# Two transformer layers, the second with differential attention and routed experts

A Trainium2 kernel in raw Bass, and a series of changes to it. Each change is traced through the code, then its result is given.

The kernel runs two layers over 256 tokens: mixed attention and a dense feed-forward, then differential attention and eight routed experts with up to three spare passes. Each engine has its own instruction stream, and only semaphores order the streams against each other. SP streams weights through a seven-slot `ring`, PE writes matmuls and transposes into the eight banks of `ps`, and ACT and DVE read those banks and hand results back through SBUF. The expert part loops over i; for each i PE gathers tokens, runs seven chunks of gate, up and down, and scatters into banks 0 to 3, which DVE adds to `h`. Waits in the loop compare running counts such as `scatter_read`, `xg_ready` and `gate_done` with expressions in i.

## The inputs

The reference program's inputs, by name, type and shape:

~~~text
x: float32 [1, 256, 1024]
positions: int32 [1, 256]
ev_norm_mix: float32 [1, 1024]
ev_w_in: float32 [1, 1024, 1952]
ev_g_cq: float32 [1, 256]
ev_g_ckv: float32 [1, 128]
ev_w_uq: float32 [1, 256, 8, 96]
ev_w_ukv: float32 [1, 128, 8, 128]
ev_a_qnorm: float32 [1, 96]
ev_a_knorm: float32 [1, 96]
ev_b_qnorm: float32 [1, 64]
ev_b_knorm: float32 [1, 64]
ev_b_rel_bias: float32 [1, 8, 257]
ev_w_out: float32 [1, 1024, 1024]
ev_norm_ff: float32 [1, 1024]
ev_ff_gate: float32 [1, 1024, 2752]
ev_ff_up: float32 [1, 1024, 2752]
ev_ff_down: float32 [1, 2752, 1024]
od_norm_mix: float32 [1, 1024]
od_w_qkv: float32 [1, 1024, 3072]
od_c_qnorm: float32 [1, 64]
od_c_knorm: float32 [1, 64]
od_lam_q1: float32 [1, 64]
od_lam_k1: float32 [1, 64]
od_lam_q2: float32 [1, 64]
od_lam_k2: float32 [1, 64]
od_c_subnorm: float32 [1, 128]
od_w_out: float32 [1, 1024, 1024]
od_norm_ff: float32 [1, 1024]
od_router: float32 [1, 1024, 8]
od_ex_gate: float32 [1, 8, 1024, 3584]
od_ex_up: float32 [1, 8, 1024, 3584]
od_ex_down: float32 [1, 8, 3584, 1024]
~~~

## The kernel

This version passes the check below. Parts that the changes do not touch are left out, as marked.

~~~python
import math
from contextlib import ExitStack
import numpy as np
import concourse.bass as bass
from concourse import mybir
F32 = mybir.dt.float32
I32 = mybir.dt.int32
ALU = mybir.AluOpType
ACT = mybir.ActivationFunctionType
AX = mybir.AxisListType
P = 128
D = 1024
T = 256
TT = T // P
DC = D // P
CHUNK = 64
EPS = 1e-6
NEG = -1e30
A_HEADS, A_NOPE, A_ROPE, A_V, A_QL, A_KVL = 8, 64, 32, 64, 256, 128
A_QK = A_NOPE + A_ROPE
B_HEADS, B_DH, B_CLIP = 8, 64, 128
EVEN_IN = A_QL + A_KVL + A_ROPE + 3 * B_HEADS * B_DH
O_CKV = A_QL
O_KR = O_CKV + A_KVL
O_BQ = O_KR + A_ROPE
O_BK = O_BQ + B_HEADS * B_DH
O_BV = O_BK + B_HEADS * B_DH
C_HEADS, C_DH, C_ROPE = 8, 64, 16
C_MIX = C_HEADS * 2 * C_DH
C_GROUPS = 2 * C_HEADS
FF = 2752
E = 8
FE = 3584
N = 512
RING = 7
SLOT = 4096
FCH = -(-FF // N)
FK = -(-FF // P)
ECH = FE // N
SPARE = 3
ITEMS = E + SPARE
FAR = 1024.0
G_MIX0, G_FF0, G_MIX1, G_FF1 = 0, 8, 16, 24
G_C = 32
G_AQ, G_AK, G_BQ, G_BK, G_CQ, G_CK, G_SUB = 35, 36, 37, 38, 39, 40, 41
G_ROWS = 42
FREQ = np.concatenate([
    np.float32(1.0) / (np.float32(theta) ** (np.arange(0, dim, 2, dtype=np.float32) / np.float32(dim)))
    for dim, theta in ((A_ROPE, 10000.0), (C_ROPE, 500000.0))]).astype(np.float32)
NF_A = A_ROPE // 2
NF_C = C_ROPE // 2
NF = NF_A + NF_C
# ... lines 53 to 55 left out
ROUND = 1.5 * 2 ** 23
PI_BELOW = 3.1415925
LAM_INIT = 0.8 - 0.6 * math.exp(-0.3 * 1)
def weight_stream():
    s = [("in", j) for j in range(-(-EVEN_IN // N))] + [("up_a", 0)]
    s += [("out0", 0), ("out0", 1)]
    for j in range(FCH):
        s += [("gate", j), ("up", j)]
    s += [("down", j) for j in range(-(-FK // 4))]
    s += [("qkv", j) for j in range(3 * C_MIX // N)]
    s += [("out1", 0), ("out1", 1)]
    return s
def expert_stream():
    s = []
    for j in range(ECH):
        s += [("gate", j), ("up", j)]
        if j >= 2:
            s.append(("down", j - 2))
    return s + [("down", ECH - 2), ("down", ECH - 1)]
STREAM = weight_stream()
FIRST_RING = 5
EXPERT = expert_stream()
assert len(EXPERT) % RING == 0 and (len(STREAM) - FIRST_RING) % RING == 0
def slot_of(n):
    return n if n < FIRST_RING else (n - FIRST_RING) % RING
def uses(n):
    return sum((2 if STREAM[m][0] == "up_a" else 1) for m in range(n + 1) if slot_of(m) == slot_of(n))
AT = {item: n for n, item in enumerate(STREAM)}
SLOT_USES = [max(uses(n) for n in range(len(STREAM)) if slot_of(n) == s) for s in range(RING)]
def trunk(nc, w, out):
    with ExitStack() as ctx:
        ctx.enter_context(nc.allow_non_contiguous_dma(reason="short gain, position and router loads"))
        def sb(name, shape, dt=F32):
            return ctx.enter_context(nc.sbuf_tensor(name, shape, dt))
        def sem(name):
            return ctx.enter_context(nc.semaphore(name))
# ... lines 92 to 131 left out
        WORK = 15168
        work = sb("work", [P, WORK])
        def carve(base, at, *dims):
            n = math.prod(dims)
            assert at + n <= base.shape[1]
            v = base[:, at:at + n]
            names = "abc"[:len(dims)]
            if len(dims) == 1:
                return v
            return v.rearrange(f"p ({' '.join(names)}) -> p {' '.join(names)}",
                               **{k: d for k, d in zip(names[1:], dims[1:])})
# ... lines 143 to 168 left out
        pt1 = carve(work, 13312, 2, 384)
        hT0 = carve(work, 0, FK, T)
        sil = carve(work, 5632, 2, N)
        prod = carve(work, 6656, 2, N)
# ... lines 173 to 178 left out
        ps = ctx.enter_context(nc.psum_tensor("ps", [P, 8, N], F32))
        rel_scratch = nc.dram_tensor("rel_scratch", (B_HEADS, 384), F32, kind="Internal").ap()
# ... lines 181 to 236 left out
        diff_done = sem("diff_done")
        p_psum = sem("p_psum")
        p_turned = sem("p_turned")
        pv_done = sem("pv_done")
        y_ready = sem("y_ready")
        yT_psum = sem("yT_psum")
        yT_ready = sem("yT_ready")
        out_psum = sem("out_psum")
        h_ready = sem("h_ready")
        lam_sums = sem("lam_sums")
        lam_exps = sem("lam_exps")
        o_normed = sem("o_normed")
        o_squared = sem("o_squared")
        o_roots = sem("o_roots")
        ff_gate_done = sem("ff_gate_done")
        ff_up_done = sem("ff_up_done")
        ff_silu = sem("ff_silu")
        ff_prod = sem("ff_prod")
        ff_turned = sem("ff_turned")
        ff_hT = sem("ff_hT")
        ff_down_used = sem("ff_down_used")
        ff_down_psum = sem("ff_down_psum")
        logits_psum = sem("logits_psum")
        gate_diff = sem("gate_diff")
        gate_exp = sem("gate_exp")
        chosen_ready = sem("chosen_ready")
        rank_psum = sem("rank_psum")
        routed = sem("routed")
        sel_ready = sem("sel_ready")
        wselT_psum = sem("wselT_psum")
        wselT_ready = sem("wselT_ready")
        gather_psum = sem("gather_psum")
        xg_ready = sem("xg_ready")
        gate_done = sem("gate_done")
        up_done = sem("up_done")
        down_done = sem("down_done")
        silu_done = sem("silu_done")
        prod_done = sem("prod_done")
        turn_done = sem("turn_done")
        hT_ready = sem("hT_ready")
        y_act = sem("y_act")
        y_vec = sem("y_vec")
        scatter_psum = sem("scatter_psum")
        scatter_read = sem("scatter_read")
        h_final = sem("h_final")
        stored = sem("stored")
        n_gains = 17
        n_rows = 10
        IN_J = -(-EVEN_IN // N)
        QKV_J = 3 * C_MIX // N
        def cols(j, total):
            return j * N, min(N, total - j * N)
        def blocks(bank, n=4):
            return ps[:, bank, 0:n * P].rearrange("p (a b) -> p a b", b=P)
        def gains(first, n, width):
            return gcol[:, first:first + n].unsqueeze(2).to_broadcast([P, n, width])
        block = ctx.enter_context(nc.Block())
        @block.sync
        def _(sp):
            sp.dma_start(h[:, :, :], w["x"][0].rearrange("(t p) d -> p t d", p=P)).then_inc(x_landed, 16)
            def slot_free(n):
                if n < FIRST_RING:
                    return
                before = [m for m in range(n) if slot_of(m) == slot_of(n)]
                if not before:
                    sp.wait_ge(pv_done, A_HEADS + B_HEADS)
                    return
                kind, j = STREAM[before[-1]]
                if kind == "in":
                    sp.wait_ge(proj_psum[0], 2 * j + 2)
                elif kind == "up_a":
                    sp.wait_ge(up_psum, 8)
                elif kind == "out0":
                    sp.wait_ge(out_psum, 4)
                elif kind == "gate":
                    sp.wait_ge(ff_gate_done, 2 * j + 2)
                elif kind == "up":
                    sp.wait_ge(ff_up_done, 2 * j + 2)
                elif kind == "down" and j == FK // 4:
                    sp.wait_ge(ff_down_psum, 4)
                elif kind == "down":
                    sp.wait_ge(ff_down_used, j + 1)
                elif kind == "qkv":
                    sp.wait_ge(proj_psum[1], 2 * j + 2)
                else:
                    sp.wait_ge(out_psum, 8)
            for n, (kind, j) in enumerate(STREAM):
                slot_free(n)
                s = slot_of(n)
                if kind in ("in", "gate", "up", "qkv"):
                    src, total = {"in": (w_in, EVEN_IN), "gate": (ff_gate, FF), "up": (ff_up, FF),
                                  "qkv": (w_qkv, 3 * C_MIX)}[kind]
                    a, m = cols(j, total)
                    sp.dma_start(carve(ring[:, s, :], 0, DC, m), src[:, :, a:a + m]).then_inc(landed[s], 16)
                elif kind == "up_a":
                    sp.dma_start(carve(ring[:, s, :], 0, 2, A_HEADS * A_QK), w_uq).then_inc(landed[s], 16)
                    sp.dma_start(ring[:, s, 2048:3072], w_ukv).then_inc(landed[s], 16)
                elif kind in ("out0", "out1"):
                    src = w_out0 if kind == "out0" else w_out1
                    sp.dma_start(carve(ring[:, s, :], 0, 4, D), src[:, 4 * j:4 * j + 4, :]).then_inc(landed[s], 16)
                else:
                    k0, k1 = 4 * j, min(4 * j + 4, FK)
                    whole = FF // P
                    if k1 <= whole:
                        sp.dma_start(carve(ring[:, s, :], 0, 4, D),
                                     ff_down[k0 * P:k1 * P, :].rearrange("(k p) n -> p k n", p=P)).then_inc(landed[s], 16)
                    else:
                        assert whole - k0 == 1
                        sp.dma_start(ring[:, s, 0:D], ff_down[k0 * P:whole * P, :]).then_inc(landed[s], 16)
                        sp.dma_start(ring[0:FF - whole * P, s, D:2 * D], ff_down[whole * P:FF, :]).then_inc(landed[s], 16)
            def load_expert(i, e, before_first):
                for q, (kind, j) in enumerate(EXPERT):
                    s = q % RING
                    used = {"gate": gate_done, "up": up_done, "down": down_done}
                    if q >= RING:
                        k, m = EXPERT[q - RING]
                        sp.wait_ge(used[k], i * ECH + m + 1)
                    elif before_first:
                        slot_free(len(STREAM) + q)
                    else:
                        k, m = EXPERT[q - RING + len(EXPERT)]
                        sp.wait_ge(used[k], i * ECH + m + 1 - ECH)
                    if kind == "down":
                        dst = carve(ring[:, s, :], 0, 4, D)
                        src = ex_down[bass.ds(e, 1), :, 4 * j:4 * j + 4, :] if not isinstance(e, int) else ex_down[e:e + 1, :, 4 * j:4 * j + 4, :]
                    else:
                        dst = carve(ring[:, s, :], 0, DC, N)
                        m = ex_gate if kind == "gate" else ex_up
                        src = m[bass.ds(e, 1), :, :, j * N:(j + 1) * N] if not isinstance(e, int) else m[e:e + 1, :, :, j * N:(j + 1) * N]
                    sp.dma_start(dst, src.rearrange("e p k n -> p (e k) n")).then_inc(landed[s], 16)
            load_expert(0, 0, True)
            with sp.Fori(1, E) as i:
                load_expert(i, i, False)
            sp.wait_ge(routed, 1)
            n_over = sp.value_load(over_i[0:1, SPARE:SPARE + 1], min_val=0, max_val=SPARE)
            for s in range(SPARE):
                with sp.If(n_over > s):
                    e = sp.value_load(over_i[0:1, s:s + 1], min_val=0, max_val=E - 1)
                    load_expert(E + s, e, False)
            sp.wait_ge(h_final, 1)
            sp.dma_start(out[0].rearrange("(t p) d -> p t d", p=P), h[:, :, :]).then_inc(stored, 16)
            sp.wait_ge(stored, 16)
        @block.gpsimd
        def _(pool):
# ... lines 381 to 398 left out
        def _(act):
            chain = [0]
            def link(ins):
                chain[0] += 1
                ins.then_inc(act_chain, 1)
                act.wait_ge(act_chain, chain[0])
# ... lines 405 to 427 left out
            def norm_roots(k):
                for t in range(TT):
                    if k == 0:
                        act.wait_ge(x_landed, 16)
                        act.wait_ge(consts_ready, n_consts)
                    else:
                        act.wait_ge(h_ready, 4 * k)
                    if k:
                        act.wait_ge(xT_psum, 4 * k)
                    link(act.activation(xs[:, t, :], h[:, t, :], ACT.Square, accum_out=ssq[:, 2 * k + t:2 * k + t + 1]))
                    act.activation(root[:, 2 * k + t:2 * k + t + 1], ssq[:, 2 * k + t:2 * k + t + 1], ACT.Sqrt,
                                   scale=1.0 / D, bias=eps[:, 0:1]).then_inc(root_ready, 1)
            def project(layer, u, total):
                for j in range(-(-total // N)):
                    a, m = cols(j, total)
                    act.wait_ge(proj_psum[layer], 2 * j + 1)
                    act.activation(u[:, 0, a:a + m], ps[:, 4 + 2 * (j % 2), 0:m], ACT.Copy).then_inc(proj_act[layer], 1)
            def turn_q(f, dst, rows, col):
                act.wait_ge(qk_psum, f + 1)
                act.activation(dst, blocks(f % 4)[0:rows], ACT.Copy, scale=gcol[0:rows, col:col + 1]).then_inc(q_turned, 1)
            def exponentials(u, unit, s):
                act.wait_ge(max_ready, unit + 1)
                act.activation(s[:, u % 8, 0:P], s[:, u % 8, 0:P], ACT.Exp,
                               bias=negmax[:, u, 0:1], accum_out=psum_l[:, u, 0:1])
                act.activation(s[:, u % 8, P:384], s[:, u % 8, P:384], ACT.Exp,
                               bias=negmax[:, u, 1:2], accum_out=psum_l[:, u, 1:2]).then_inc(exp_done, 1)
            def turn_p(head, pt):
                act.wait_ge(p_psum, head + 1)
                if head >= 2:
                    act.wait_ge(pv_done, head - 1)
                act.activation(pt[:, head % 2, :], ps[:, 2 + head % 2, 0:384], ACT.Copy).then_inc(p_turned, 1)
            def turn_y(layer):
                for f in range(4):
                    half, t = divmod(f, TT)
                    act.wait_ge(yT_psum, 4 * layer + f + 1)
                    scale = 1.0 if layer == 0 else gcol[:, G_SUB:G_SUB + 1]
                    act.activation(xT[:, 4 * half:4 * half + 4, t * P:(t + 1) * P], blocks(f), ACT.Copy,
                                   scale=scale).then_inc(yT_ready, 1)
# ... lines 466 to 503 left out
            FS = TT * FCH
# ... lines 505 to 545 left out
            def expert(i):
                act.wait_ge(wselT_psum, i + 1)
                act.activation(wselT, blocks(4, 2), ACT.Copy).then_inc(wselT_ready, 1)
                for j in range(ECH + 1):
                    if j < ECH:
                        act.wait_ge(gate_done, i * ECH + j + 1)
                        if j >= 2:
                            act.wait_ge(prod_done, i * ECH + j - 1)
                        act.activation(sil[:, j % 2, :], ps[:, 2 * (j % 2), :], ACT.Silu).then_inc(silu_done, 1)
                    if j >= 1:
                        act.wait_ge(turn_done, i * ECH + j)
                        if j >= 3:
                            act.wait_ge(down_done, i * ECH + j - 2)
                        act.activation(hT1[:, (j - 1) % 2, :, :], blocks(4 + (j - 1) % 2), ACT.Copy).then_inc(hT_ready, 1)
                act.wait_ge(down_done, i * ECH + ECH)
                act.activation(ysb[:, 0:N], ps[:, 6, :], ACT.Copy).then_inc(y_act, 1)
# ... lines 562 to 569 left out
        def _(dve):
            chain = [0]
            def link(ins):
                chain[0] += 1
                ins.then_inc(vec_chain, 1)
                dve.wait_ge(vec_chain, chain[0])
# ... lines 576 to 588 left out
            def turn_gains():
                dve.wait_ge(gains_turned, 1)
                dve.tensor_copy(gcol[:, :], ps[:, 7, 0:G_ROWS]).then_inc(gains_ready, 1)
                dve.wait_ge(gains_ready, 1)
                dve.tensor_scalar(gcol[:, G_SUB:G_SUB + 1], gcol[:, G_SUB:G_SUB + 1], 1.0 - LAM_INIT, None,
                                  ALU.mult).then_inc(gains_ready, 1)
            def project(layer, u, total):
                for j in range(-(-total // N)):
                    a, m = cols(j, total)
                    dve.wait_ge(proj_psum[layer], 2 * j + 2)
                    dve.tensor_copy(u[:, 1, a:a + m], ps[:, 5 + 2 * (j % 2), 0:m]).then_inc(proj_vec[layer], 1)
            def rotate(x1, x2, cos, sin, tmp):
                dve.tensor_tensor(tmp[0], x1, cos, ALU.mult)
                dve.tensor_tensor(tmp[1], x2, sin, ALU.mult)
                dve.tensor_tensor(tmp[2], x2, cos, ALU.mult)
                link(dve.tensor_tensor(tmp[3], x1, sin, ALU.mult))
                dve.tensor_tensor(x1, tmp[0], tmp[1], ALU.subtract)
                link(dve.tensor_tensor(x2, tmp[2], tmp[3], ALU.add))
            def turn_k(f, dst, rows, col):
                dve.wait_ge(qk_psum, f + 1)
                dve.tensor_scalar(dst, blocks(f % 4)[0:rows], gcol[0:rows, col:col + 1], None, ALU.mult).then_inc(k_turned, 1)
            def scores(u, unit, s, scale, added, slot_head):
                dve.wait_ge(scores_psum, unit + 1)
                if slot_head is not None:
                    dve.wait_ge(p_psum, slot_head + 1)
                dve.scalar_tensor_tensor(out=s[:, u % 8, :], in0=ps[:, unit % 2, 0:384], scalar=scale, in1=added,
                                         op0=ALU.mult, op1=ALU.add).then_inc(scores_read, 1)
                dve.wait_ge(scores_read, unit + 1)
                dve.tensor_reduce(negmax[:, u, 0:1], s[:, u % 8, 0:P], AX.X, ALU.max, negate=True)
                dve.tensor_reduce(negmax[:, u, 1:2], s[:, u % 8, P:384], AX.X, ALU.max, negate=True).then_inc(max_ready, 1)
            def add_out(count, banks, sem_psum, base):
                for n in range(4):
                    t, nn = divmod(n, 2)
                    dve.wait_ge(sem_psum, base + n + 1)
                    dve.tensor_tensor(h[:, t, nn * N:(nn + 1) * N], h[:, t, nn * N:(nn + 1) * N],
                                      ps[:, banks[n], :], ALU.add).then_inc(h_ready, 1)
            dve.wait_ge(rel_landed, 16)
            dve.tensor_copy(rel[:, 2 * B_CLIP + 1:384],
                            rel[:, 2 * B_CLIP:2 * B_CLIP + 1].to_broadcast([B_HEADS, 383 - 2 * B_CLIP])).then_inc(rel_extended, 1)
            dve.wait_ge(rows_landed, 16 * n_rows)
            dve.wait_ge(consts_ready, n_consts)
            dve.tensor_copy(slots_f[:, :], slots_i[:, :])
# ... lines 631 to 656 left out
            def reversed_keys(head, first, n):
                last = bias_rev[:, head, T - 1 - first:T - first]
                return bass.AP(last.tensor, last.offset, [[st, P], [-1, n]])
# ... lines 660 to 707 left out
            def tables(first, n, groups):
                return [trig[:, m, :, first:first + n].unsqueeze(2).to_broadcast([P, TT, groups, n]) for m in (1, 0)]
# ... lines 710 to 718 left out
            def head_outputs(layer, first, heads, width, banks, y, dst_col):
                for t in range(TT):
                    for n, bank in enumerate(banks[t]):
                        k = heads // len(banks[t])
                        c = first + n * k * (2 if layer else 1)
                        r = rinv[:, c:c + k, t] if not layer else rinv[:, c:c + 2 * k:2, t]
                        o = y[:, t, dst_col + n * N:dst_col + (n + 1) * N].rearrange("p (g d) -> p g d", d=width)
                        ins = dve.tensor_tensor(o, ps[:, bank, :].rearrange("p (g d) -> p g d", d=width),
                                                r.unsqueeze(2).to_broadcast([P, k, width]), ALU.mult)
                return ins
# ... lines 729 to 741 left out
            for s in range(TT * FCH):
# ... lines 743 to 747 left out
                dve.tensor_tensor(prod[:, s % 2, 0:m], sil[:, s % 2, 0:m], ps[:, 2 * (s % 2) + 1, 0:m], ALU.mult).then_inc(ff_prod, 1)
            add_out(1, [6, 7, 0, 1], ff_down_psum, 0)
            norm_apply(2, G_MIX1)
            dve.wait_ge(lam_exps, 1)
# ... lines 752 to 768 left out
            rotate(g4[:, :, :, 0:NF_C], g4[:, :, :, NF_C:C_ROPE], cos, sin, rot_c)
            dve.engine_nop().then_inc(qk_normed, 1)
            for t in range(TT):
                for half in range(2):
                    turn_k(12 + 4 * t + 2 * half + 1, ktc[:, 4 * half:4 * half + 4, t * P:(t + 1) * P], P, G_CK)
            def difference(i):
                dve.wait_ge(exp_done, 16 + 2 * i + 2)
                link(dve.reciprocal(rinv[:, 2 * i:2 * i + 2, :], psum_l[:, 2 * i:2 * i + 2, :]))
                link(dve.scalar_tensor_tensor(out=coef[:, i, :], in0=psum_l[:, 2 * i, :], scalar=lams[:, 5:6],
                                              in1=rinv[:, 2 * i + 1, :], op0=ALU.mult, op1=ALU.mult))
                a, b = (2 * i) % 8, (2 * i + 1) % 8
                for t, (c0, c1) in enumerate(((0, P), (P, 384))):
                    ins = dve.scalar_tensor_tensor(out=s1[:, a, c0:c1], in0=s1[:, b, c0:c1], scalar=coef[:, i, t:t + 1],
                                                   in1=s1[:, a, c0:c1], op0=ALU.mult, op1=ALU.add)
                ins.then_inc(diff_done, 1)
# ... lines 784 to 800 left out
            def per_token(a):
                return a.unsqueeze(2).to_broadcast([P, TT, E])
# ... lines 803 to 806 left out
            def top(src, m, key, hot):
                link(dve.tensor_reduce(gs[:, m, :], g[:, src, :, :], AX.X, ALU.max))
                link(dve.tensor_tensor(g[:, key, :, :], g[:, src, :, :], per_token(gs[:, m, :]), ALU.is_equal))
                link(dve.tensor_tensor(g[:, key, :, :], g[:, key, :, :], keys, ALU.mult))
                link(dve.tensor_reduce(gs[:, m + 1, :], g[:, key, :, :], AX.X, ALU.max))
                link(dve.tensor_tensor(g[:, hot, :, :], g[:, key, :, :], per_token(gs[:, m + 1, :]), ALU.is_equal))
# ... lines 813 to 824 left out
            dve.tensor_tensor(comb[:, :, 0:E], g[:, 7, :, :], g[:, 8, :, :], ALU.add)
            dve.wait_ge(chosen_ready, 1)
            link(dve.tensor_scalar(g[:, 9, :, :], g[:, 6, :, :], -FAR, FAR, ALU.mult, ALU.add))
            dve.wait_ge(rank_psum, 1)
            dve.tensor_tensor(rank[:, :, 0:E], g[:, 9, :, :], ps[:, 5, 0:TT * E].rearrange("p (t e) -> p t e", e=E), ALU.add)
            link(dve.tensor_scalar(load8[:, 0, :], ps[:, 5, TT * E:(TT + 1) * E], float(P), None, ALU.is_gt))
            link(dve.memset(load8[:, 1, :], 0.0))
            for e in range(1, E):
                link(dve.tensor_tensor(load8[:, 1, e:e + 1], load8[:, 1, e - 1:e], load8[:, 0, e - 1:e], ALU.add))
            dve.tensor_tensor(over_s[:, SPARE:SPARE + 1], load8[:, 1, E - 1:E], load8[:, 0, E - 1:E], ALU.add)
            for s in range(SPARE):
                link(dve.scalar_tensor_tensor(out=load8[:, 2, :], in0=load8[:, 1, :], scalar=float(s), in1=load8[:, 0, :],
                                              op0=ALU.is_equal, op1=ALU.mult))
                pick = load8[:, 2:3, :].to_broadcast([P, TT, E])
                dve.tensor_reduce(over_s[:, 4:5], load8[:, 2, :], AX.X, ALU.add)
                dve.tensor_tensor(load8[:, 3, :], load8[:, 2, :], slots_f[:, 0:E], ALU.mult)
                dve.tensor_tensor(g[:, 10, :, :], pick, rank[:, :, 0:E], ALU.mult)
                link(dve.tensor_tensor(g[:, 11, :, :], pick, comb[:, :, 0:E], ALU.mult))
                dve.tensor_reduce(over_s[:, s:s + 1], load8[:, 3, :], AX.X, ALU.add)
                dve.tensor_scalar(over_s[:, 5:6], over_s[:, 4:5], -FAR, FAR - P, ALU.mult, ALU.add)
                dve.tensor_reduce(gs[:, 9, :], g[:, 10, :, :], AX.X, ALU.add)
                link(dve.tensor_reduce(comb[:, :, E + s], g[:, 11, :, :], AX.X, ALU.add))
                link(dve.tensor_scalar(rank[:, :, E + s], gs[:, 9, :], over_s[:, 5:6], None, ALU.add))
            dve.tensor_copy(over_i[:, :], over_s[:, 0:4]).then_inc(routed, 1)
            def expert(i):
                for t in range(TT):
                    r, c = rank[:, t, bass.ds(i, 1)], comb[:, t, bass.ds(i, 1)]
                    dve.tensor_scalar(sel[:, t, :], slots_f[:, :], r, None, ALU.is_equal)
                    ins = dve.tensor_scalar(wsel[:, t, :], slots_f[:, :], r, c, ALU.is_equal, ALU.mult)
                ins.then_inc(sel_ready, 1)
                for half in range(2):
                    dve.wait_ge(gather_psum, 2 * i + half + 1)
                    dve.tensor_tensor(xg[:, 4 * half:4 * half + 4, :], blocks(6 + half), gains(G_FF1 + 4 * half, 4, P),
                                      ALU.mult).then_inc(xg_ready, 1)
                for j in range(ECH):
                    dve.wait_ge(silu_done, i * ECH + j + 1)
                    dve.wait_ge(up_done, i * ECH + j + 1)
                    if j >= 2:
                        dve.wait_ge(turn_done, i * ECH + j - 1)
                    dve.tensor_tensor(prod[:, j % 2, :], sil[:, j % 2, :], ps[:, 2 * (j % 2) + 1, :], ALU.mult).then_inc(prod_done, 1)
                dve.wait_ge(down_done, i * ECH + ECH)
                dve.tensor_copy(ysb[:, N:D], ps[:, 7, :]).then_inc(y_vec, 1)
                for n in range(4):
                    t, nn = divmod(n, 2)
                    dve.wait_ge(scatter_psum, 4 * i + n + 1)
                    dve.tensor_tensor(h[:, t, nn * N:(nn + 1) * N], h[:, t, nn * N:(nn + 1) * N], ps[:, n, :],
                                      ALU.add).then_inc(scatter_read, 1)
                dve.wait_ge(scatter_read, 4 * i + 5)
            dve.wait_ge(routed, 1)
            dve.engine_nop().then_inc(scatter_read, 1)
            with dve.Fori(0, E) as i:
                expert(i)
            n_over = dve.value_load(over_i[0:1, SPARE:SPARE + 1], min_val=0, max_val=SPARE)
            for s in range(SPARE):
                with dve.If(n_over > s):
                    expert(E + s)
            dve.engine_nop().then_inc(h_final, 1)
        @block.tensor
        def _(pe):
            def arrived(kind, j):
                n = AT[kind, j]
                extra = 1 if kind == "down" and 4 * j + 4 > FF // P else 0
                pe.wait_ge(landed[slot_of(n)], 16 * (uses(n) + extra_before(n) + extra))
            def extra_before(n):
                last = AT["down", -(-FK // 4) - 1]
                return 1 if n > last and slot_of(n) == slot_of(last) else 0
            def norm_turn(k):
                for t in range(TT):
                    pe.wait_ge(xs_ready, 2 * k + t + 1)
                    for c in range(DC):
                        ins = pe.transpose(ps[:, 2 * t + c // 4, (c % 4) * P:(c % 4 + 1) * P], xs[:, t, c * P:(c + 1) * P], ident[:, :])
                        if c % 4 == 3:
                            ins.then_inc(xT_psum, 1)
            def project(layer, kind, total, k):
                pe.wait_ge(xT_ready, 4 * k + 4)
                for j in range(-(-total // N)):
                    m = cols(j, total)[1]
                    arrived(kind, j)
                    wv = carve(ring[:, slot_of(AT[kind, j]), :], 0, DC, m)
                    for t in range(TT):
                        if j >= 2:
                            pe.wait_ge((proj_act if t == 0 else proj_vec)[layer], j - 1)
                        for c in range(DC):
                            ins = pe.matmul(ps[:, 4 + (2 * j + t) % 4, 0:m], xT[:, c, t * P:(t + 1) * P], wv[:, c, :],
                                            start=(c == 0), stop=(c == DC - 1))
                        ins.then_inc(proj_psum[layer], 1)
            def turn_heads(f, src, rows):
                if f % 12 >= 4:
                    pe.wait_ge(k_turned if f % 2 else q_turned, f // 2 - 1)
                for n in range(4):
                    ins = pe.transpose(ps[0:rows, f % 4, n * P:(n + 1) * P], src(n), ident[:, :])
                ins.then_inc(qk_psum, 1)
            def scores(unit, q, k):
                if unit % 16 >= 2:
                    pe.wait_ge(scores_read, unit - 1)
                b = unit % 2
                pe.matmul(ps[:, b, 0:P], q(0), k(P), start=True, stop=True)
                pe.matmul(ps[:, b, P:384], q(1), k(T), start=True, stop=True).then_inc(scores_psum, 1)
            def turn_p(head, ready, count, s, slot):
                pe.wait_ge(ready, count)
                if head >= 2:
                    pe.wait_ge(p_turned, head - 1)
                for n in range(3):
                    ins = pe.transpose(ps[:, 2 + head % 2, n * P:(n + 1) * P], s[:, slot, n * P:(n + 1) * P], ident[:, :])
                ins.then_inc(p_psum, 1)
            def weigh_values(head, pt, v, out0, out1):
                pe.wait_ge(p_turned, head + 1)
                p = pt[:, head % 2, :]
                pe.matmul(out0, p[:, 0:P], v(0), start=True, stop=True)
                pe.matmul(out1, p[:, P:2 * P], v(0), start=True, stop=False)
                pe.matmul(out1, p[:, 2 * P:384], v(1), start=False, stop=True).then_inc(pv_done, 1)
            def out_projection(layer):
                for f in range(4):
                    half, t = divmod(f, TT)
                    if t == 0:
                        pe.wait_ge(y_ready, 2 * layer + half + 1 if layer == 0 else 3)
                    for n in range(4):
                        c = 4 * half + n
                        ins = pe.transpose(ps[:, f, n * P:(n + 1) * P], xs[:, t, c * P:(c + 1) * P], ident[:, :])
                    ins.then_inc(yT_psum, 1)
                pe.wait_ge(yT_ready, 4 * layer + 4)
                kind = f"out{layer}"
                for k in range(DC):
                    if k % 4 == 0:
                        arrived(kind, k // 4)
                    wv = carve(ring[:, slot_of(AT[kind, k // 4]), :], 0, 4, D)
                    for n in range(4):
                        t, nn = divmod(n, 2)
                        ins = pe.matmul(ps[:, 4 + n, :], xT[:, k, t * P:(t + 1) * P], wv[:, k % 4, nn * N:(nn + 1) * N],
                                        start=(k == 0), stop=(k == DC - 1))
                        if k == DC - 1:
                            ins.then_inc(out_psum, 1)
            pe.wait_ge(consts_ready, n_consts)
            pe.wait_ge(gains_landed, 16 * n_gains)
            pe.transpose(ps[:, 7, 0:G_ROWS], gain_rows[:, :], ident[0:G_ROWS, 0:G_ROWS]).then_inc(gains_turned, 1)
            norm_turn(0)
            project(0, "in", EVEN_IN, 0)
            for t in range(TT):
                pe.wait_ge(c_normed, t + 1)
                for n in range(3):
                    ins = pe.transpose(ps[:, t, n * P:(n + 1) * P], u0[:, t, n * P:(n + 1) * P], ident[:, :])
# ... lines 966 to 991 left out
            for i in range(heads + 3):
                if i < A_HEADS:
                    scores(i, lambda t: qta[0:A_QK, i, t * P:(t + 1) * P], lambda n: kta[0:A_QK, i, 0:n])
                elif i < heads:
                    pair, m = divmod(i - A_HEADS, 2)
                    r = slice(m * B_DH, (m + 1) * B_DH)
# ... lines 998 to 1012 left out
            FS = TT * FCH
# ... lines 1014 to 1037 left out
            banks = [6, 7, 0, 1]
            for k in range(FK):
                if k % 4 == 0:
                    arrived("down", k // 4)
                r = min(P, FF - k * P)
                wv = carve(ring[:, slot_of(AT["down", k // 4]), :], 0, 4, D)
                for n in range(4):
                    t, nn = divmod(n, 2)
                    ins = pe.matmul(ps[:, banks[n], :], hT0[0:r, k, t * P:(t + 1) * P], wv[0:r, k % 4, nn * N:(nn + 1) * N],
                                    start=(k == 0), stop=(k == FK - 1))
                    if k == FK - 1:
                        ins.then_inc(ff_down_psum, 1)
                if k % 4 == 3:
                    ins.then_inc(ff_down_used, 1)
# ... lines 1052 to 1061 left out
            for i in range(C_HEADS + 2):
                if i < C_HEADS:
                    for m in range(2):
                        r = slice(m * C_DH, (m + 1) * C_DH)
                        scores(16 + 2 * i + m, lambda t: qtc[r, i, t * P:(t + 1) * P], lambda n: ktc[r, i, 0:n])
                if i >= 1 and i <= C_HEADS:
                    turn_p(16 + i - 1, diff_done, i, s1, (2 * (i - 1)) % 8)
                if i >= 2:
                    n = i - 2
                    c = (n % 4) * P
                    weigh_values(16 + n, pt1, lambda t: u1[:, t, 2 * C_MIX + n * P:2 * C_MIX + (n + 1) * P],
                                 ps[:, 4 + n // 4, c:c + P], ps[:, 6 + n // 4, c:c + P])
            out_projection(1)
            norm_turn(3)
            pe.wait_ge(xT_ready, 16)
            pe.wait_ge(rows_landed, 16 * n_rows)
            for t in range(TT):
                for c in range(DC):
                    ins = pe.matmul(ps[:, 4, t * E:(t + 1) * E], xT[:, c, t * P:(t + 1) * P], router[:, c, :],
                                    start=(c == 0), stop=(c == DC - 1))
            ins.then_inc(logits_psum, 1)
            pe.wait_ge(chosen_ready, 1)
            chosen = gate_t[:, 6, :, :]
            pe.matmul(ps[:, 5, 0:E], tri[:, :], chosen[:, 0, :], start=True, stop=True)
            pe.matmul(ps[:, 5, E:2 * E], ones[:, :], chosen[:, 0, :], start=True, stop=False)
            pe.matmul(ps[:, 5, E:2 * E], tri[:, :], chosen[:, 1, :], start=False, stop=True)
            pe.matmul(ps[:, 5, 2 * E:3 * E], ones[:, :], chosen[:, 0, :], start=True, stop=False)
            pe.matmul(ps[:, 5, 2 * E:3 * E], ones[:, :], chosen[:, 1, :], start=False, stop=True).then_inc(rank_psum, 1)
            pe.wait_ge(routed, 1)
            base = [SLOT_USES[s] for s in range(RING)]
            last = AT["down", -(-FK // 4) - 1]
            base[slot_of(last)] += 1
            def expert(i):
                def landed_at(q):
                    pe.wait_ge(landed[q % RING], i * (16 * len(EXPERT) // RING) + 16 * (base[q % RING] + q // RING + 1))
                pe.wait_ge(sel_ready, i + 1)
                for t in range(TT):
                    ins = pe.transpose(ps[:, 4, t * P:(t + 1) * P], wsel[:, t, :], ident[:, :])
                ins.then_inc(wselT_psum, 1)
                for c in range(DC):
                    for t in range(TT):
                        ins = pe.matmul(ps[:, 6 + c // 4, (c % 4) * P:(c % 4 + 1) * P], xs[:, t, c * P:(c + 1) * P], sel[:, t, :],
                                        start=(t == 0), stop=(t == TT - 1))
                    if c % 4 == 3:
                        ins.then_inc(gather_psum, 1)
                pe.wait_ge(xg_ready, 2 * i + 2)
                pe.wait_ge(wselT_ready, i + 1)
                pe.wait_ge(scatter_read, 4 * i + 1)
                def down(j):
                    q = EXPERT.index(("down", j))
                    landed_at(q)
                    pe.wait_ge(hT_ready, i * ECH + j + 1)
                    wv = carve(ring[:, q % RING, :], 0, 4, D)
                    for k in range(4):
                        for nn in range(2):
                            ins = pe.matmul(ps[:, 6 + nn, :], hT1[:, j % 2, k, :], wv[:, k, nn * N:(nn + 1) * N],
                                            start=(j == 0 and k == 0), stop=(j == ECH - 1 and k == 3))
                    ins.then_inc(down_done, 1)
                for j in range(ECH + 2):
                    if j < ECH:
                        if j >= 2:
                            pe.wait_ge(silu_done, i * ECH + j - 1)
                            pe.wait_ge(prod_done, i * ECH + j - 1)
                        for kind, bank, done in (("gate", 0, gate_done), ("up", 1, up_done)):
                            q = EXPERT.index((kind, j))
                            landed_at(q)
                            wv = carve(ring[:, q % RING, :], 0, DC, N)
                            for c in range(DC):
                                ins = pe.matmul(ps[:, 2 * (j % 2) + bank, :], xg[:, c, :], wv[:, c, :],
                                                start=(c == 0), stop=(c == DC - 1))
                            ins.then_inc(done, 1)
                    if 1 <= j <= ECH:
                        pe.wait_ge(prod_done, i * ECH + j)
                        if j >= 3:
                            pe.wait_ge(hT_ready, i * ECH + j - 2)
                        for n in range(4):
                            ins = pe.transpose(ps[:, 4 + (j - 1) % 2, n * P:(n + 1) * P], prod[:, (j - 1) % 2, n * P:(n + 1) * P], ident[:, :])
                        ins.then_inc(turn_done, 1)
                    if j >= 2:
                        down(j - 2)
                pe.wait_ge(y_act, i + 1)
                pe.wait_ge(y_vec, i + 1)
                for n in range(4):
                    t, nn = divmod(n, 2)
                    pe.matmul(ps[:, n, :], wselT[:, t, :], ysb[:, nn * N:(nn + 1) * N], start=True, stop=True).then_inc(scatter_psum, 1)
            with pe.Fori(0, E) as i:
                expert(i)
            n_over = pe.value_load(over_i[0:1, SPARE:SPARE + 1], min_val=0, max_val=SPARE)
            for s in range(SPARE):
                with pe.If(n_over > s):
                    expert(E + s)
        @block.gpsimd
        def _(pool):
            pool.wait_ge(rel_extended, 1)
            pool.dma_start(rel_scratch, rel[:, :]).then_inc(rel_stored, 16)
            pool.wait_ge(rel_stored, 16)
            for head in range(B_HEADS):
                shifted = bass.AP(rel_scratch.tensor, head * 384 + 1, [[1, P], [1, T]])
                pool.dma_start(bias_rev[:, head, :], shifted).then_inc(bias_landed, 16)
_INS = ['x', 'positions', 'ev_norm_mix', 'ev_w_in', 'ev_g_cq', 'ev_g_ckv', 'ev_w_uq', 'ev_w_ukv',
# ... lines 1162 to 1166 left out
def kernel(**inputs):
# ... lines 1168 to 1173 left out
    for name in _INS:
        a = _np.ascontiguousarray(inputs[name])
        arrays[f"in_{name}_dram"] = a
        aps[name] = nc.dram_tensor(f"in_{name}_dram", a.shape, _mybir.dt.from_np(a.dtype), kind="ExternalInput").ap()
    out = nc.dram_tensor("out_0_dram", (1, T, D), _mybir.dt.float32, kind="ExternalOutput").ap()
# ... lines 1179 to 1182 left out
~~~

## The check

Each version is built for the chip and then run in the instruction-level simulator with its race detector on. The run must end, and the outputs must be finite and agree with the reference within bounds. A version can fail by a data race (a PSUM bank conflict among them), a semaphore race, a deadlock, NaN or inf, wrong values, a read of memory that it has not written, or a refusal by the build. The simulator fills memory that was never written with NaN and refuses most reads of bytes that still belong to an earlier tile.

## Change 1, to the kernel above

~~~diff
--- before.py
+++ after.py
@@ -869,9 +869,8 @@
                     dve.wait_ge(scatter_psum, 4 * i + n + 1)
                     dve.tensor_tensor(h[:, t, nn * N:(nn + 1) * N], h[:, t, nn * N:(nn + 1) * N], ps[:, n, :],
                                       ALU.add).then_inc(scatter_read, 1)
-                dve.wait_ge(scatter_read, 4 * i + 5)
+                dve.wait_ge(scatter_read, 4 * i + 4)
             dve.wait_ge(routed, 1)
-            dve.engine_nop().then_inc(scatter_read, 1)
             with dve.Fori(0, E) as i:
                 expert(i)
             n_over = dve.value_load(over_i[0:1, SPARE:SPARE + 1], min_val=0, max_val=SPARE)
@@ -915,7 +914,7 @@
                     ins = pe.transpose(ps[0:rows, f % 4, n * P:(n + 1) * P], src(n), ident[:, :])
                 ins.then_inc(qk_psum, 1)
             def scores(unit, q, k):
-                if unit % 16 >= 2:
+                if unit % 16 >= 2 or unit == 16:
                     pe.wait_ge(scores_read, unit - 1)
                 b = unit % 2
                 pe.matmul(ps[:, b, 0:P], q(0), k(P), start=True, stop=True)
@@ -1106,7 +1105,7 @@
                         ins.then_inc(gather_psum, 1)
                 pe.wait_ge(xg_ready, 2 * i + 2)
                 pe.wait_ge(wselT_ready, i + 1)
-                pe.wait_ge(scatter_read, 4 * i + 1)
+                pe.wait_ge(scatter_read, 4 * i)
                 def down(j):
                     q = EXPERT.index(("down", j))
                     landed_at(q)
~~~

The change drops DVE's `engine_nop` increment of `scatter_read`, lowers DVE's and PE's waits on it by one, and makes `scores` wait at unit 16 too. Two things are to be checked: whether `scatter_read` at `4 * i` keeps expert i's matmuls off `ps` banks 0 to 3 until the previous expert's reads finish, and whether `scores_read` reaches 15 before unit 16 needs it.

In DVE's `expert`, four additions to `h` read `ps[:, n, :]` for n = 0 to 3, and each adds one to `scatter_read`; nothing else raises it now. After i experts the count is 4i, so `pe.wait_ge(scatter_read, 4 * i)` holds expert i's gate and up matmuls until the last bank 3 read of expert i - 1 is complete. DVE's own wait asks for 4i + 4, which its four additions supply. At i = 0 PE asks for 0. Banks 0 to 3 last held the transposes of `norm_turn(3)`, and PE has already passed `pe.wait_ge(xT_ready, 16)` and `pe.wait_ge(routed, 1)`.

In `scores`, DVE adds one to `scores_read` per unit and then waits for `unit + 1` itself. Layer 1 starts at unit 16, so layer 0 supplies 16 increments. The fifteenth is unit 14's, which needs `scores_psum` 15 from matmuls that PE queued ahead of unit 16. Nothing in that chain depends on unit 16, so asking for 15 closes no circle.

Verdict: it passes the check.

Result: the version passed the check.

## Change 2, on top of change 1

~~~diff
--- before.py
+++ after.py
@@ -869,8 +869,9 @@
                     dve.wait_ge(scatter_psum, 4 * i + n + 1)
                     dve.tensor_tensor(h[:, t, nn * N:(nn + 1) * N], h[:, t, nn * N:(nn + 1) * N], ps[:, n, :],
                                       ALU.add).then_inc(scatter_read, 1)
-                dve.wait_ge(scatter_read, 4 * i + 4)
+                dve.wait_ge(scatter_read, 4 * i + 5)
             dve.wait_ge(routed, 1)
+            dve.engine_nop().then_inc(scatter_read, 1)
             with dve.Fori(0, E) as i:
                 expert(i)
             n_over = dve.value_load(over_i[0:1, SPARE:SPARE + 1], min_val=0, max_val=SPARE)
~~~

The change restores DVE's `engine_nop` increment of `scatter_read` and its `4 * i + 5` wait, leaving PE's wait at `4 * i`. Two things are to be checked: whether PE's waits keep each expert's gate and up matmuls off `ps` bank 3 until DVE's last read of it for the previous expert, and whether DVE's increments reach `4 * i + 5` in every expert.

With the `engine_nop`, `scatter_read` is 1 before the loop and gains 4 per expert, so it is 4i + 1 once expert i - 1 is fully read. PE's `4 * i` is met after 1 + 4(i - 1) + 3 increments, when the n = 3 read of bank 3 may still be running. PE has, however, first passed `pe.wait_ge(xg_ready, 2 * i + 2)`. DVE raises `xg_ready` in expert i only after it has left expert i - 1 through `dve.wait_ge(scatter_read, 4 * i + 5)`, which for that expert means 4i + 1 and includes the bank 3 read. The gate and up matmuls stand behind both PE waits, so bank 3 is free when j = 1 writes it.

DVE's count at the end of expert i is 1 + 4(i + 1) = 4i + 5, exactly what its wait asks. The four additions need `scatter_psum` up to 4i + 4, which PE's four scatter matmuls give. Spare passes run as E + s for consecutive s on both engines, each reading `n_over` from `over_i`, so the index still equals the number of experts done.

Verdict: it passes the check.

Result: the version passed the check.

## Change 3, to the kernel above

~~~diff
--- before.py
+++ after.py
@@ -1106,7 +1106,7 @@
                         ins.then_inc(gather_psum, 1)
                 pe.wait_ge(xg_ready, 2 * i + 2)
                 pe.wait_ge(wselT_ready, i + 1)
-                pe.wait_ge(scatter_read, 4 * i + 1)
+                pe.wait_ge(scatter_read, 4 * i)
                 def down(j):
                     q = EXPERT.index(("down", j))
                     landed_at(q)
~~~

The change lowers PE's wait on `scatter_read` in `expert` from `4 * i + 1` to `4 * i`, leaving DVE's `engine_nop` increment and `4 * i + 5` wait in place. Two things are to be checked: whether DVE's last read of `ps` bank 3 for one expert precedes PE's next write there, and whether PE's wait at i = 0 leaves banks 0 to 3 free of earlier readers.

DVE's `engine_nop` puts `scatter_read` at 1, and the four additions to `h` in each expert add 4. The n = 3 addition, which reads bank 3, brings the count to 4i + 1 at the end of expert i - 1. PE's new bound 4i is met one increment earlier, so this wait alone leaves that read open. The line two above it is `pe.wait_ge(xg_ready, 2 * i + 2)`. DVE produces those increments inside expert i, after its `dve.wait_ge(scatter_read, 4 * i + 5)` at the end of expert i - 1 has seen 4i + 1. PE's first write of bank 3, the up matmuls at j = 1, therefore follows the read.

At i = 0 the bound is 0 and passes at once. Before it PE has waited for `yT_ready` 8, which covers ACT's `turn_y` reads of banks 0 to 3, and for `xT_ready` 16 after `norm_turn(3)` refilled those banks. Logits and ranks use banks 4 and 5. PE also waits for `routed` and for `xg_ready` 2, both raised by DVE after its earlier work, so no reader of banks 0 to 3 remains.

Verdict: it passes the check.

Result: the version passed the check.

## Change 4, on top of change 1

~~~diff
--- before.py
+++ after.py
@@ -312,8 +312,6 @@
                     sp.wait_ge(ff_gate_done, 2 * j + 2)
                 elif kind == "up":
                     sp.wait_ge(ff_up_done, 2 * j + 2)
-                elif kind == "down" and j == FK // 4:
-                    sp.wait_ge(ff_down_psum, 4)
                 elif kind == "down":
                     sp.wait_ge(ff_down_used, j + 1)
                 elif kind == "qkv":
@@ -914,7 +912,7 @@
                     ins = pe.transpose(ps[0:rows, f % 4, n * P:(n + 1) * P], src(n), ident[:, :])
                 ins.then_inc(qk_psum, 1)
             def scores(unit, q, k):
-                if unit % 16 >= 2 or unit == 16:
+                if unit % 16 >= 2:
                     pe.wait_ge(scores_read, unit - 1)
                 b = unit % 2
                 pe.matmul(ps[:, b, 0:P], q(0), k(P), start=True, stop=True)
~~~

The change removes the `ff_down_psum` branch from `slot_free`, so every "down" slot waits on `ff_down_used`, and removes the unit 16 case from the wait in `scores`. Two things are to be checked: whether `ff_down_used` reaches `j + 1` for the last "down" chunk, and whether every earlier reader of `ps` bank 0 is done before `scores` writes it at unit 16.

FK is 22, since 2752 / 128 = 21.5, so "down" has six chunks, j = 0 to 5, and the last holds only k = 20 and 21. PE adds to `ff_down_used` under `if k % 4 == 3:`, at k = 3, 7, 11, 15 and 19: five increments. With the special branch gone, `slot_free` asks `j + 1` = 6 for the last chunk, one more than the program ever makes.

At unit 16, DVE's `scores` follows each bank read with its own wait on `scores_read`, so layer 0's reads are over before DVE reaches `turn_k` at f = 13. That supplies the `k_turned` 7 which `turn_heads` awaits at f = 17. The removed wait counted those reads alone, so this place holds.

("down", 5) is load 24 in slot 5, and the next load there is ("out1", 0), number 31. The six qkv loads go out before it, so PE runs layer 1's attention, and then `arrived("out1", 0)` wants `landed[5]` at 80. Loads 10 and 17 gave one transfer each and load 24 two: 64. PE waits for SP; SP waits for a sixth increment from a loop PE has already finished. `out_psum` stays 4, so DVE's `add_out` and then ACT's `norm_roots(3)` stop too.

Verdict: it deadlocks.

Result: the version deadlocked.

~~~text
DeadlockException: Deadlock detected!
simulate(): machine quiescent with 52 timeline(s) still parked — deadlock:
  core 0 I-1033: parked on SemWait { wait: SyncWait { sync_type: semaphore, id: 161, ant_name: Some("h_ready"), wait_mode: sem_ge_imm, wait_value: Some(12), wait_reg: None }, receive_overhead_ns: 4 }
  core 0 I-113: parked on SemWait { wait: SyncWait { sync_type: semaphore, id: 173, ant_name: Some("ff_down_used"), wait_mode: sem_ge_imm, wait_value: Some(6), wait_reg: None }, receive_overhead_ns: 0 }
  core 0 I-1804: parked on SemWait { wait: SyncWait { sync_type: semaphore, id: 160, ant_name: Some("out_psum"), wait_mode: sem_ge_imm, wait_value: Some(5), wait_reg: None }, receive_overhead_ns: 7 }
[cut]
~~~

## Change 5, on top of change 1

~~~diff
--- before.py
+++ after.py
@@ -914,7 +914,7 @@
                     ins = pe.transpose(ps[0:rows, f % 4, n * P:(n + 1) * P], src(n), ident[:, :])
                 ins.then_inc(qk_psum, 1)
             def scores(unit, q, k):
-                if unit % 16 >= 2 or unit == 16:
+                if unit % 16 >= 2:
                     pe.wait_ge(scores_read, unit - 1)
                 b = unit % 2
                 pe.matmul(ps[:, b, 0:P], q(0), k(P), start=True, stop=True)
~~~

The change removes the unit 16 case from the condition in `scores`, so that unit no longer waits on `scores_read`. Two things are to be checked: whether every earlier read of `ps` bank 0 is ordered before unit 16's matmuls write it, and whether the `unit - 1` wait from unit 18 on holds each write until DVE has read the score two units back.

Unit 16 writes bank 0. DVE's `scores` read that bank for even units of layer 0, and each read is followed by `dve.wait_ge(scores_read, unit + 1)` on DVE itself. DVE therefore reaches the layer 1 `turn_k` calls, which follow `add_out(1, [6, 7, 0, 1], ff_down_psum, 0)`, only with those reads complete. `turn_heads` at f = 17 waits for `k_turned` 7; odd f up to 11 gave six, so the seventh is `turn_k` at 13. ACT's `turn_q` reads bank 0 at f = 12 and 16. `turn_heads` at 16 waits for `q_turned` 7, the read at 12. The activation at 16 both reads bank 0 and writes q columns that unit 16 takes as `q(1)`, with no wait between its two matmuls, so the order that makes the operand valid also ends the read. The removed wait, on a DVE count, never covered it.

From unit 18 on, `scores_read` must be `unit - 1`. Layer 0 gives 16 and unit 16 the seventeenth, so unit 18 asks 17: the read two units back in the same bank. Each later unit asks one more.

Verdict: it passes the check.

Result: the version passed the check.

## Change 6, on top of change 5

~~~diff
--- before.py
+++ after.py
@@ -1105,7 +1105,7 @@
                         ins.then_inc(gather_psum, 1)
                 pe.wait_ge(xg_ready, 2 * i + 2)
                 pe.wait_ge(wselT_ready, i + 1)
-                pe.wait_ge(scatter_read, 4 * i)
+                pe.wait_ge(scatter_read, 4 * i + 1)
                 def down(j):
                     q = EXPERT.index(("down", j))
                     landed_at(q)
~~~

The change raises PE's wait on `scatter_read` in `expert` from `4 * i` to `4 * i + 1`, leaving DVE's increments and its `4 * i + 4` wait as they are. Two things are to be checked: whether DVE's additions to `h` for one expert are complete before PE next writes `ps` banks 0 to 3, and whether `scatter_read` reaches `4 * i + 1` without expert i's own scatter matmuls.

DVE's only increments of `scatter_read` are its four additions to `h` per expert, so after i experts the count is 4i. PE's bound of 4i + 1 is above that, so it cannot pass while any addition of expert i - 1 is outstanding. Banks 0 to 3 are protected from an early write.

The increment that lifts the count from 4i to 4i + 1 is the n = 0 addition of expert i. It stands behind `dve.wait_ge(scatter_psum, 4 * i + n + 1)`, and PE raises `scatter_psum` with the scatter matmuls at the end of the same expert. At i = 0 the count is 0 and PE asks for 1.

PE stops there, ahead of expert 0's first gate matmul, so `gate_done` stays 0. ACT has copied `wselT` and waits for `gate_done` 1 before that expert's first Silu, so `silu_done` stays 0. DVE has given `xg_ready` 2 and waits for `silu_done` 1, well before its additions. PE waits for DVE, DVE for ACT, ACT for PE. SP also stops: its eighth expert load needs `gate_done` 1 to reuse slot 0.

Verdict: it deadlocks.

Result: the version deadlocked.

~~~text
DeadlockException: Deadlock detected!
simulate(): machine quiescent with 6 timeline(s) still parked — deadlock:
  Core 0: PE waits for DVE, DVE waits for ACT, ACT waits for PE.
  The program has branches, so an instruction said to be still to come may never run.
  Core 0: PE is stuck at I-4664 (FusedRegOps, just before kernel.py:1129): scatter_read (Sem196) is 0 and must be >= 1. DVE I-2015 (TensorTensor, kernel.py:870) would add 1, but comes 22 instructions after I-1973, where DVE is stuck; 15 more instructions would add to it.
  Core 0: DVE is stuck at I-1973 (EventSemaphore, just before kernel.py:864): silu_done (Sem189) is 0 and must be >= 1. ACT I-1058 (Activation, kernel.py:554) would add 1, but ACT is stuck at it; 27 more instructions would add to it.
[cut]
~~~
